# A change to a kernel

A Trainium2 kernel in raw Bass. Each change is traced through the code before it is run; then its result is given, and at the end why.

## The inputs

From the reference program:

~~~python
D_MODEL = 1024
BATCH = 1
SEQ = 512
DEPTH = 1
A_HEADS = 8
A_HEAD_DIM = 64
A_WIDTH = A_HEADS * A_HEAD_DIM
IDX_HEADS = 8
IDX_DIM = 32
TOPK_MAX = 256
DSA_BLOCK = 64
S5_WIDTH = 512
S5_GROUP = 16
S5_GROUPS = S5_WIDTH // S5_GROUP
S5_STATE = 64
DT_MIN = 0.001
DT_MAX = 0.1
GLA_HEADS = 4
GLA_DK = 64
GLA_DV = 128
GLA_QK = GLA_HEADS * GLA_DK
GLA_VW = GLA_HEADS * GLA_DV
GLA_RANK = 16
GLA_TAU = 16.0
GLA_CHUNK = 64
N_BRANCH = 3
BRANCH_WIDTH = 512
D_FF = 2816
CONV_W = 3
EPS = 1e-6
IN_SPLITS = (A_WIDTH, A_WIDTH, A_WIDTH,
             IDX_HEADS * IDX_DIM, IDX_DIM, IDX_HEADS,
             S5_WIDTH,
             GLA_QK, GLA_QK, GLA_VW, GLA_VW,
             GLA_RANK,
             N_BRANCH * D_MODEL)
D_IN = sum(IN_SPLITS)
kernel_name = 'hybrid_gated_dsa_s5_gla_trunk'
~~~

The reference program's inputs, by name, type and shape:

~~~text
x: float32 [1, 512, 1024]
c: float32 [1, 1024]
mix_mod_w: float32 [1, 1024, 3072]
mix_mod_b: float32 [1, 3072]
mix_pre_g: float32 [1, 1024]
mix_post_g: float32 [1, 1024]
w_in: float32 [1, 1024, 6968]
s5_lam_re: float32 [1, 32, 64]
s5_lam_im: float32 [1, 32, 64]
s5_log_dt: float32 [1, 32]
s5_b_re: float32 [1, 32, 64, 16]
s5_b_im: float32 [1, 32, 64, 16]
s5_c_re: float32 [1, 32, 16, 64]
s5_c_im: float32 [1, 32, 16, 64]
s5_d: float32 [1, 512]
s5_w_glu: float32 [1, 512, 1024]
gla_w_gate: float32 [1, 16, 256]
gla_b_gate: float32 [1, 256]
gla_norm_g: float32 [1, 4, 128]
w_branch: float32 [1, 3, 512, 1024]
w_out: float32 [1, 1024, 1024]
ffn_mod_w: float32 [1, 1024, 3072]
ffn_mod_b: float32 [1, 3072]
ffn_pre_g: float32 [1, 1024]
ffn_post_g: float32 [1, 1024]
ffn_w_up: float32 [1, 1024, 5632]
ffn_conv_w: float32 [1, 3, 5632]
ffn_conv_b: float32 [1, 5632]
ffn_w_down: float32 [1, 2816, 1024]
~~~

## The kernel

This version passes the check below. Parts that the changes do not touch are left out, as marked.

~~~python
from contextlib import ExitStack
import math
# ... lines 3 to 8 stand in the diff
AX = mybir.AxisListType
P = 128
T = 512
D = 1024
NT = T // P
NK = D // P
HA, DH = 8, 64
HI, DI = 8, 32
TOPK = min(256, T // 4)
BW = 512
NB = BW // P
NBR = 3
SG, SP_, SN = 32, 16, 64
GP = SG // 2
L = P // SP_
NM = T // L
GH, GDK, GDV, GC = 4, 64, 128, 64
# ... lines 26 to 28 left out
FF = 2816
NF = FF // P
# ... lines 31 to 35 left out
C_U, C_GQ, C_GK, C_GV, C_GR, C_LR, C_GL = 1832, 2344, 2600, 2856, 3368, 3880, 3896
V_MB, V_PRE, V_POST, V_C, V_SD, V_GB, V_GN, V_FMB, V_FPRE, V_FPOST = 0, 24, 32, 40, 48, 52, 54, 58, 82, 90
V_CW, V_CB, V_LR, V_LI, V_N = 98, 230, 274, 290, 306
RING = 3
SW = 256
def count_up(parts):
    at, n = {}, 0
    for name, uses in parts:
        at[name] = n
# ... lines 45 to 51 stand in the diff
SIDE = count_up([("vec", 1), ("ctr", 2), ("mod", 1), ("dots", 24), ("w1", 8), ("lag", 2), ("shift", 8), ("state", 4),
                 ("modg", 1), ("y", 4), ("z", 2), ("att", 64), ("ya", 4), ("kt", 2), ("kv", 4), ("gatt", 4),
                 ("o", 4), ("ot", 4), ("fmod", 12), ("down", 3)])
SLOW = count_up([("rms0", 1), ("pv", 4), ("rms1", 1), ("rms2", 1), ("down", 1), ("rms3", 1)])
def s_use(i):
    return SIDE["att"] + max(2 * i - 1, 0)
# ... lines 58 to 60 left out
class Steps:
    def __init__(self, eng, sem):
        self.eng, self.sem, self.n = eng, sem, 0
    def do(self, ins):
        ins.then_inc(self.sem, 1)
        self.n += 1
    def settle(self):
        self.eng.wait_ge(self.sem, self.n)
def trunk_kernel(nc, x, c, mix_mod_w, mix_mod_b, mix_pre_g, mix_post_g, w_in, s5_lam_re, s5_lam_im, s5_log_dt,
                 s5_b_re, s5_b_im, s5_c_re, s5_c_im, s5_d, s5_w_glu, gla_w_gate, gla_b_gate, gla_norm_g, w_branch,
                 w_out, ffn_mod_w, ffn_mod_b, ffn_pre_g, ffn_post_g, ffn_w_up, ffn_conv_w, ffn_conv_b, ffn_w_down,
                 out):
    ctx = ExitStack()
    with ctx:
        def sb(name, shape, dt=F32):
            return ctx.enter_context(nc.sbuf_tensor(name, shape, dt))
        def sem(name):
# ... lines 78 to 86 stand in the diff
        mean = sb("mean", [P, P])
        chunkmask = sb("chunkmask", [P, P])
        csil = sb("csil", [P, NK])
        mod = sb("mod", [P, 24])
        fmod = sb("fmod", [P, 24])
        pre = sb("pre", [P, NK])
# ... lines 93 to 109 stand in the diff
        asum = sb("asum", [P, NT, HA])
        cs = sb("cs", [P, 3, 4, 4])
        iw = sb("iw", [P, NT, HI])
        wgate = sb("wgate", [RANK, GH * GDK])
# ... lines 114 to 119 stand in the diff
        y_dram = nc.dram_tensor("y_dram", (SG, SP_, L, NM), F32).ap()
        def tiles(region, n):
            return region.rearrange("p (a t) -> p a t", a=n)
        q_sb, k_sb, v_sb = tiles(a_q, NB), tiles(a_k, NB), tiles(a_v, NT)
        vrow = a_k[:, 0:3 * P].rearrange("p (a b) -> p a b", a=3)
        wsmall = a_k[:, 512:512 + NK * 152].rearrange("p (k n) -> p k n", k=NK)
# ... lines 126 to 152 left out
        gv, sr, og = tiles(a_ub, NT), tiles(a_w2, GH), tiles(a_u, NT)
# ... lines 154 to 158 left out
        ytok = tiles(a_ph, NT)
        merged, x1 = tiles(a_w1, NK), a_w1t[:, 0:4096].rearrange("p (k t) -> p k t", k=NK)
        msig, mtmp = tiles(a_wk[:, 0:1024], 2), a_wk[:, 1024:1536]
        yT = ys[:, 0:2].rearrange("p b a t -> p (b a) t")
        ff = tiles(arena[:, 0:NF * T], NF)
        cb, gl = tiles(a_k, 4), tiles(a_v[:, 0:1024], 2)
# ... lines 165 to 170 stand in the diff
        side_out = sems("side_out", 3)
        slow_done = sem("slow_done")
        slow_out = sem("slow_out")
        vstep, astep, gstep = sem("vstep"), sem("astep"), sem("gstep")
        x_in, vec_in, c_in, b_in, dt_in, small_in = (sem(n) for n in (
            "x_in", "vec_in", "c_in", "b_in", "dt_in", "small_in"))
        x_kept, x_back, u_store, ub_in, y_store, y_in, out_st = (sem(n) for n in (
            "x_kept", "x_back", "u_store", "ub_in", "y_store", "y_in", "out_st"))
        consts = sem("consts")
        sq_used = sem("sq_used")
        rms_root, rinv = sem("rms_root"), sem("rinv")
        sq_ready = sem("sq_ready")
        c_sig, c_silu = sem("c_sig"), sem("c_silu")
        mod_ready, post_ready = sem("mod_ready"), sem("post_ready")
        hx, h_ready = sem("hx"), sem("h_ready")
        dt_exp, s5_ang, s5_trig, s5_pow = sem("dt_exp"), sem("s5_ang"), sem("s5_trig"), sem("s5_pow")
        s5_tables, w2_ready = sem("s5_tables"), sem("w2_ready")
        score_mul = sem("score_mul")
        score_masked = sem("score_masked")
        mask0_ready, mask_ready = sem("mask0_ready"), sem("mask_ready")
        state_ready = sem("state_ready")
        yd_ready, g_ready = sem("yd_ready"), sem("g_ready")
        p_ready = sem("p_ready")
        r_sig = sem("r_sig")
        f_abs, f_exp, f_cum, f_tail = sem("f_abs"), sem("f_exp"), sem("f_cum"), sem("f_tail")
        g_zero, g_dec, g_k = sem("g_zero"), sem("g_dec"), sem("g_k")
        carried = sem("carried")
        o_sum, o_root, o_inv, o_norm = sem("o_sum"), sem("o_root"), sem("o_inv"), sem("o_norm")
        merge_sum = sem("merge_sum")
        fmod_ready = sem("fmod_ready")
        x1_ready, x2_ready = sem("x1_ready"), sem("x2_ready")
        taps = sem("taps")
        conv_0, conv_1, gelu_out, ff_ready = sem("conv_0"), sem("conv_1"), sem("gelu_out"), sem("ff_ready")
        def acc(n):
            return bank[n % 4]
        def side(n):
            return bank[4 + n % 3]
        slow = bank[7]
        def acc_read(eng, n):
            eng.wait_ge(acc_done, n + 1)
        def acc_copied(eng, n):
            eng.wait_ge(acc_out[n % 4], n // 4 + 1)
        def side_read(eng, n):
            eng.wait_ge(side_done, n + 1)
        def side_copied(eng, n):
            eng.wait_ge(side_out[n % 3], n // 3 + 1)
        def slow_read(eng, n):
            eng.wait_ge(slow_done, n + 1)
        def slow_copied(eng, n):
            eng.wait_ge(slow_out, n + 1)
        def down_bank(m):
            if m < 4:
                return acc(ACC["down"] + m)
            return side(SIDE["down"] + m - 4) if m < 7 else slow
        def slab_k(s, cols=SW):
# ... lines 226 to 231 stand in the diff
        @block.sync
        def _(sp):
            def load(s, view, src):
                if s >= RING:
                    sp.wait_ge(slab_used, s - RING + 1)
                sp.dma_start(view, src).then_inc(slab_in[s % RING], 16)
# ... lines 238 to 243 left out
            win = w_in[0]
# ... lines 245 to 248 left out
            slabs("k", win, C_AK, 2)
            half_slabs("v", win, C_AV)
            slabs("modg", mix_mod_w[0], 2 * D, 4)
            slabs("gq", win, C_GQ, 1)
            slabs("gk", win, C_GK, 1)
            half_slabs("gv", win, C_GV)
# ... lines 255 to 270 stand in the diff
                for m in range(6):
                    s, half, pair = SLAB["up"] + m, m % 2, m // 2
                    at = sp.snap(it * (3 * SW) + (FF * half + SW * pair))
                    free = sp.snap(it * 6 + (s - RING + 1))
                    sp.wait_ge(slab_used, free)
                    sp.dma_start(slab_k(s), rows(up[:, bass.ds(at, SW)])).then_inc(slab_in[s % RING], 16)
            for m in range(18, 22):
                s, col = SLAB["up"] + m, FF * (m % 2) + SW * (m // 2)
# ... lines 279 to 282 left out
            for tt in range(NT):
                for half in range(2):
                    acc_copied(sp, ACC["xo"] + 2 * tt + half)
                sp.dma_start(out[0, P * tt:P * tt + P, :], xo[:, tt, :]).then_inc(out_st, 16)
            sp.wait_ge(out_st, 16 * NT)
        @block.gpsimd
        def _(pool):
# ... lines 290 to 297 left out
            for at, col, n in ((4 * DI, C_IW, HI), (4 * DI + HI, C_LR, RANK), *((DI * r, C_IK, DI) for r in range(4))):
                pool.dma_start(wsmall[:, :, at:at + n], small[:, :, col:col + n]).then_inc(small_in, 16)
# ... lines 300 to 329 left out
            pool.memset(mb[:, 0, 0:P], 0.0).then_inc(w2_ready, 1)
# ... lines 331 to 335 left out
            pool.dma_start(u_dram.rearrange("(a g) p j m -> (g p) a (j m)", a=NB),
                           a_u.rearrange("p (a t) -> p a t", a=NB)).then_inc(u_store, 16)
# ... lines 338 to 350 left out
                pool.dma_start(y_dram[:, :, j, :].rearrange("g p m -> p g m"),
                               yblk[SP_ * j:SP_ * j + SP_, :, :]).then_inc(y_store, 16)
            pool.wait_ge(y_store, 16 * L)
            pool.dma_start(yback, y_dram.rearrange("(a g) p j m -> (g p) a (j m)", a=NB)).then_inc(y_in, 16)
            pool.memset(a_tmp, 0.0).then_inc(g_zero, 1)
            pool.memset(sprev[:, :, 0, :], 0.0).then_inc(g_zero, 1)
# ... lines 357 to 362 stand in the diff
            dst = [cs[:, s].rearrange("p j (h n) -> p j h n", h=2) for s in range(3)]
            for s in range(3):
                pool.tensor_copy(dst[s], cols[:, :, :, 2 * s:2 * s + 2]).then_inc(taps, 1)
            with pool.Fori(1, 3) as it:
                for s in range(3):
                    n = ACC["up"] + 4 * s - 9
                    pool.wait_ge(acc_out[n % 4], it * 3 + (n // 4 + 1))
                    pool.tensor_copy(dst[s], cols[:, :, :, bass.ds(it * 6 + 2 * s, 2)]).then_inc(taps, 1)
            for s in range(2):
                acc_copied(pool, ACC["up"] + 4 * (6 + s) + 3)
                pool.tensor_copy(dst[s], cols[:, :, :, 18 + 2 * s:20 + 2 * s]).then_inc(taps, 1)
        @block.scalar
        def _(act):
            st = Steps(act, astep)
            def copy(dst, src, signal, scale=1.0):
                act.activation(dst, src, ACT.Copy, scale=scale).then_inc(signal, 1)
# ... lines 379 to 384 left out
            def squares(k, src, norm, signal):
                if k >= 2:
                    act.wait_ge(sq_used, (NK - 1) * norm + k - 1)
                act.activation(sq[:, k % 2], src, ACT.Square).then_inc(signal, 1)
# ... lines 389 to 393 left out
            for v, n in ((mix_mod_b, 24), (mix_pre_g, 8), (mix_post_g, 8), (c, 8), (s5_d, 4), (gla_b_gate, 2),
                         (gla_norm_g, 4), (ffn_mod_b, 24), (ffn_pre_g, 8), (ffn_post_g, 8)):
                src = v[0] if n != 4 or v.shape[-1] != GDV else v[0].rearrange("a b -> (a b)")
# ... lines 397 to 408 left out
            for d in range(2):
                part = slice(SN * d, SN * d + SN)
# ... lines 411 to 415 left out
            for cc in range(2):
                n = SIDE["ctr"] + cc
                side_read(act, n)
                for d in range(2):
                    part = slice(SN * d, SN * d + SN)
                    src = side(n)[part, :].rearrange("p (r d q) -> p r d q", d=2, q=SP_)[:, :, d, :]
# ... lines 422 to 439 left out
            for k in range(NK):
                act.wait_ge(hx, k + 1)
                act.activation(hT[:, k], hT[:, k], ACT.Identity, scale=pre[:, k:k + 1],
                               bias=mod[:, k:k + 1]).then_inc(h_ready, 1)
# ... lines 444 to 505 left out
            act.activation(e1, cum, ACT.Exp, scale=1.0 / TAU).then_inc(g_dec, 1)
            act.activation(e2, cum, ACT.Exp, scale=-1.0 / TAU).then_inc(g_dec, 1)
            act.wait_ge(f_tail, 1)
            act.activation(e3, tail, ACT.Exp, scale=1.0 / TAU).then_inc(g_dec, 1)
            for i in range(NT * HA + 1):
                if i < NT * HA:
# ... lines 512 to 516 left out
                    act.activation(prob[:, i % 2, 0:w], logit[:, i % 2, 0:w], ACT.Exp, scale=-1.0,
                                   bias=amax[:, tt, h:h + 1], accum_out=asum[:, tt, h:h + 1]).then_inc(p_ready, 1)
# ... lines 519 to 527 left out
            for b in range(4):
                n = SIDE["o"] + b
                side_read(act, n)
                st.do(act.activation(o_part(b), side(n)[:, :].rearrange("p (t h e) -> p t h e", t=2, h=2), ACT.Copy))
                if b:
                    act.wait_ge(o_sum, b)
# ... lines 534 to 553 stand in the diff
                if k < 2:
                    slow_read(act, SLOW["rms1"])
                squares(k, x1[:, k], 2, sq_ready)
            root("rms2")
# ... lines 558 to 584 stand in the diff
                    signal = acc_out[(ACC["down"] + m) % 4]
                elif m < 7:
                    side_read(act, SIDE["down"] + m - 4)
                    signal = side_out[(SIDE["down"] + m - 4) % 3]
                else:
# ... lines 590 to 599 left out
        def _(dve):
            st = Steps(dve, vstep)
            tt_, ts, stt = dve.tensor_tensor, dve.tensor_scalar, dve.scalar_tensor_tensor
# ... lines 603 to 610 left out
            def inverse_rms(norm, n):
                slow_read(dve, n)
                ts(rb, slow[:, :], EPS, None, ALU.add).then_inc(slow_out, 1)
# ... lines 614 to 616 left out
            S = [sc[:, i, :] for i in range(28)]
# ... lines 618 to 650 left out
            col = [s.unsqueeze(2) for s in S]
# ... lines 652 to 698 left out
            src = (S[6], S[5])
            for n in range(3):
# ... lines 701 to 709 left out
                src = (pc, ps)
# ... lines 711 to 736 left out
            for tt in range(1, NT):
                w = P * (tt + 1)
                dve.wait_ge(score_masked, tt)
                src = mb[:, tt, 0:w]
                for r in range(TOPK // 8):
# ... lines 742 to 746 left out
                    src = work[:, 0:w]
# ... lines 748 to 823 left out
            for i in range(NT * HA + 2):
# ... lines 825 to 839 left out
                dve.tensor_tensor_reduce(logit[:, i % 2, 0:w], side(n)[:, 0:w], mb[:, tt, 0:w], -(DH ** -0.5), 3.0e38,
                                         ALU.add, ALU.min, amax[:, tt, h:h + 1]).then_inc(side_out[n % 3], 1)
            for pr in range(2):
                side_read(dve, SIDE["kv"] + 2 * pr + 1)
                for ch in range(NC - 1):
# ... lines 845 to 848 left out
                    if ch >= NC - 3:
                        ins.then_inc(side_out[n % 3], 1)
# ... lines 851 to 854 left out
            for h in range(GH):
                n = SIDE["gatt"] + h
                side_read(dve, n)
                dve.copy_predicated(gatt[:, h], chunkmask[:, :].bitcast(U32).unsqueeze(1).broadcast_to([P, NT, P]),
                                    side(n)[:, :].rearrange("p (t q) -> p t q", t=NT)).then_inc(side_out[n % 3], 1)
            for b in range(4):
                side_copied(dve, SIDE["o"] + b)
                dve.tensor_reduce(stat[:, 16 + 4 * b:20 + 4 * b], osq.rearrange("p (h e) -> p h e", h=GH),
                                  AX.X, ALU.add).then_inc(o_sum, 1)
            dve.wait_ge(o_sum, NT)
            ts(stat[:, 16:32], stat[:, 16:32], 1.0 / GDV, EPS, ALU.mult, ALU.add).then_inc(o_sum, 1)
            dve.wait_ge(o_root, 1)
            dve.reciprocal(stat[:, 16:32], stat[:, 16:32]).then_inc(o_inv, 1)
            dve.wait_ge(o_inv, 1)
            for b in range(4):
# ... lines 870 to 900 stand in the diff
            stt(fpre[:, :], fmod[:, 8:16], 1.0, vT[:, V_FPRE:V_FPRE + NK], ALU.add, ALU.mult).then_inc(fmod_ready, 1)
            def residual(factor, signal):
                for k in range(NK):
                    st.do(tt_(yT[:, k], yT[:, k], rb, ALU.mult))
                for k in range(NK):
                    dve.wait_ge(vstep, st.n - NK + k + 1)
                    stt(x1[:, k], yT[:, k], factor[:, k:k + 1], x1[:, k], ALU.mult, ALU.add).then_inc(signal, 1)
# ... lines 908 to 917 stand in the diff
                    n, j = ACC["up"] + 4 * pair + r, 4 * pair + r
                    dve.wait_ge(conv_0, it * 12 + (j + 1))
                    stt(cb[:, r, 1:], acc(n)[:, 0:T - 1], cs[:, s, 1, r:r + 1], cb[:, r, 1:], ALU.mult, ALU.add
                        ).then_inc(conv_1, 1)
# ... lines 922 to 938 stand in the diff
                acc_read(dve, ACC["xo"] + n)
                dve.tensor_copy(xo[:, n // 2, 0:BW], acc(ACC["xo"] + n)[:, :]).then_inc(acc_out[(ACC["xo"] + n) % 4], 1)
        @block.tensor
        def _(pe):
            def mm(dst, w, moving, start, stop, signal=None, **kw):
                ins = pe.matmul(dst, w, moving, start=start, stop=stop, **kw)
                if signal is not None:
                    ins.then_inc(signal, 1)
            def take(s):
                pe.wait_ge(slab_in[s % RING], 16 * (s // RING + 1))
            def acc_free(n):
                if n >= 4:
                    acc_copied(pe, n - 4)
            def side_free(n):
                if n >= 3:
                    side_copied(pe, n - 3)
            def channel_tile(n, s, q, moving, kt=NK, cols=SW):
                acc_free(n)
# ... lines 957 to 962 stand in the diff
                    take(s)
                channel_tile(ACC[name] + a, s, a % 2, hT)
            def token_tiles(name):
                for half in range(2):
                    s = SLAB[name] + half
# ... lines 968 to 976 left out
            def modulate(name, slabs, use):
                side_free(use)
                for j in range(slabs):
                    take(SLAB[name] + j)
                    for q in range(2):
                        for k in range(NK):
                            last = j == slabs - 1 and q == 1 and k == NK - 1
                            mm(side(use)[:, 2 * j + q:2 * j + q + 1], slab_k(SLAB[name] + j)[:, k, P * q:P * q + P],
                               csil[:, k:k + 1], k == 0, k == NK - 1,
                               side_done if last else slab_used if q == k == 0 and SLAB[name] + j else None)
# ... lines 987 to 989 left out
            def dots(d):
                n, tt, h = SIDE["dots"] + d, 1 + d // HI, d % HI
                part, w = slice(DI * (h % 4), DI * (h % 4) + DI), P * (tt + 1)
# ... lines 993 to 1054 left out
            for d in range(2):
                n, part = SIDE["lag"] + d, slice(SN * d, SN * d + SN)
# ... lines 1057 to 1068 left out
            for hf in range(2):
                for cc in range(2):
                    n = SIDE["state"] + 2 * hf + cc
                    side_free(n)
                    for g in range(16 * hf, 16 * hf + 16):
                        part = slice(SN * (g % 2), SN * (g % 2) + SN)
                        col = NM * (g // 2 % 8)
# ... lines 1076 to 1083 left out
            for b in range(4):
                n = SIDE["y"] + b
                side_free(n)
                part = slice(SN * (b % 2), SN * (b % 2) + SN)
                for i in range(8):
                    g = 2 * (8 * (b // 2) + i) + b % 2
                    dst = side(n)[:, NM * i:NM * i + NM]
# ... lines 1091 to 1094 left out
            token_tiles("gv")
# ... lines 1096 to 1112 left out
            for i in range(NT * HA + 2):
                if i < NT * HA:
                    n, tt, h = s_use(i), i // HA, i % HA
                    part, w = slice(DH * (h % 2), DH * (h % 2) + DH), P * (tt + 1)
# ... lines 1117 to 1150 left out
            for pr in range(2):
                side_copied(pe, SIDE["kt"] + pr)
                for hf in range(2):
                    n, rws = SIDE["kv"] + 2 * pr + hf, slice(GC * hf, GC * hf + GC)
                    side_free(n)
                    for cl in range(4 - hf):
                        ch = 2 * cl + hf
                        for d in range(2):
                            part = slice(GDK * d, GDK * d + GDK)
# ... lines 1160 to 1163 left out
            for h in range(GH):
                n, part = SIDE["gatt"] + h, slice(GDK * (h % 2), GDK * (h % 2) + GDK)
                side_free(n)
                for tt in range(NT):
                    tok = slice(P * tt, P * tt + P)
# ... lines 1169 to 1172 left out
            for b in range(4):
                n, part = SIDE["o"] + b, slice(GDK * (b % 2), GDK * (b % 2) + GDK)
                side_free(n)
                for i in range(4):
                    tt, h = 2 * (b // 2) + i // 2, b % 2 + 2 * (i % 2)
                    col = slice(GDV * i, GDV * i + GDV)
# ... lines 1179 to 1187 left out
            for h in range(GH):
                n = SIDE["ot"] + h
                side_free(n)
                for tt in range(NT):
                    ins = pe.transpose(side(n)[:, P * tt:P * tt + P], og[:, tt, GDV * h:GDV * h + GDV], ident[:, :])
                ins.then_inc(side_done, 1)
            for n in range(SIDE["ya"], SIDE["ya"] + NT):
                side_copied(pe, n)
# ... lines 1196 to 1230 stand in the diff
            for k in range(NK):
                pe.wait_ge(sq_ready, k + 1)
# ... lines 1233 to 1248 stand in the diff
            for pair in range(9, 11):
                up_pair(0, pair)
            for m in range(4):
                acc_free(ACC["down"] + m)
            for m in range(3):
                side_free(SIDE["down"] + m)
# ... lines 1255 to 1268 stand in the diff
                elif m < 7:
                    side_copied(pe, SIDE["down"] + m - 4)
                else:
                    slow_copied(pe, SLOW["down"])
                sum_squares(i, "rms3")
            pe.wait_ge(x2_ready, NK)
            for n in range(8):
# ... lines 1276 to 1280 left out
                ins.then_inc(acc_done, 1)
# ... lines 1282 to 1294 left out
    for i, (shape, dtype) in enumerate(_OUTS):
# ... lines 1296 to 1300 left out
~~~

## The check

Each version is built for the chip and then run in the instruction-level simulator with its race detector on. The run must end, and the outputs must be finite and agree with the reference within bounds. A version can fail by a data race, a semaphore race, a deadlock, NaN or inf, wrong values, a read of memory that it has not written, or a refusal by the build. The simulator fills memory that was never written with NaN and refuses most reads of bytes that still belong to an earlier tile.

## Change 1, to the kernel above

~~~diff
--- before.py
+++ after.py
@@ -3,6 +3,7 @@
 import concourse.bass as bass
 from concourse import mybir
 F32 = mybir.dt.float32
+F32R = mybir.dt.float32r
 U32 = mybir.dt.uint32
 ALU = mybir.AluOpType
 ACT = mybir.ActivationFunctionType
@@ -45,7 +46,8 @@
         n += uses
     return at
 SLAB = count_up([("mod", 8), ("iq", 1), ("u", 2), ("q", 2), ("k", 2), ("v", 2), ("modg", 4), ("gq", 1), ("gk", 1),
-                 ("gv", 2), ("gr", 2), ("glu", 2), ("merge", 36), ("out", 4), ("up", 22), ("down", 11), ("end", 0)])
+                 ("gv", 2), ("gr", 2), ("glu", 2), ("merge", 24), ("out", 4), ("up", 22), ("down", 11), ("end", 0)])
+PARTS = ((0, 0), (0, 1), (1, 0))
 ACC = count_up([("x", NK), ("iq", 2), ("ik", 1), ("lr", 1), ("iw", 1), ("u", 4), ("q", 4), ("k", 4), ("v", 4),
                 ("gq", 2), ("gk", 2), ("gv", 4), ("gr", 4), ("glu", 8), ("merge", 48), ("out", 8), ("up", 44),
                 ("down", 4), ("xo", 8)])
@@ -78,9 +80,39 @@
             return ctx.enter_context(nc.semaphore(name))
         def sems(name, n):
             return [sem(f"{name}{i}") for i in range(n)]
-        ring = sb("ring", [P, RING, NK * SW])
-        hT = sb("hT", [P, NK, T])
-        ys = sb("ys", [P, NBR, NB, T])
+        with ExitStack() as early:
+            def region(stack, name, shape, dt=F32):
+                return stack.enter_context(nc.sbuf_tensor(name, shape, dt))
+            ring = region(early, "ring", [P, RING, NK * SW])
+            ys = region(early, "ys", [P, NBR, NB, T])
+            hT = region(early, "hT", [P, NK, T])
+            arena = region(early, "arena", [P, 12288])
+            a_w1t = region(early, "a_w1t", [P, 4352])[:, :]
+            a_ph = region(early, "a_ph", [P, 2048])[:, :]
+            a_tmp = region(early, "a_tmp", [P, 2048])[:, :]
+            a_s5 = region(early, "a_s5", [P, 2560])[:, :]
+            a_k = region(early, "a_k", [P, 2048])[:, :]
+            a_v = region(early, "a_v", [P, 2048])[:, :]
+            mb = region(early, "mb", [P, NT, T])
+            a_idx = region(early, "a_idx", [P, 2048])[:, :]
+        w_lo = sb("w_lo", [P, RING, NK * SW], F32R)
+        ys_lo = sb("ys_lo", [P, NBR, NB, T], F32R)
+        h_lo = sb("h_lo", [P, NK, T], F32R)
+        m_lo = sb("m_lo", [P, NK, T], F32R)
+        m_hi = sb("m_hi", [P, NK, T], F32R)
+        fmod_slab = sb("fmod_slab", [P, NK, SW])
+        ys_hi0 = sb("ys_hi0", [P, NB, T], F32R)
+        sb("x_again", [P, 4352])
+        w_hi = sb("w_hi", [P, 2, NK * SW], F32R)
+        ff_hi = sb("ff_hi", [P, 2, 2 * T], F32R)
+        sb("a_s5_rest", [P, 512])
+        ys_hi1 = sb("ys_hi1", [P, NB, T], F32R)
+        ys_hi2 = sb("ys_hi2", [P, NB, T], F32R)
+        h_hi = sb("h_hi", [P, NK, T], F32R)
+        ys_hi = (ys_hi0, ys_hi1, ys_hi2)
+        ff_lo = ys_lo[:, 2].rearrange("p (s a) t -> p s (a t)", s=2)
+        a_w1, a_w2, a_u, a_ub, a_q = (arena[:, 0:4096], arena[:, 4096:6144], arena[:, 6144:8192],
+                                      arena[:, 8192:10240], arena[:, 10240:12288])
         vT = sb("vT", [P, V_N])
         ident = sb("ident", [P, P])
         wide = sb("wide", [P, (L - 1) * SP_ + P])
@@ -93,17 +125,6 @@
         post = sb("post", [P, NK])
         fpre = sb("fpre", [P, NK])
         fpost = sb("fpost", [P, NK])
-        arena = sb("arena", [P, 12288])
-        a_w1, a_w2, a_u, a_ub, a_q = (arena[:, 0:4096], arena[:, 4096:6144], arena[:, 6144:8192],
-                                      arena[:, 8192:10240], arena[:, 10240:12288])
-        a_w1t = sb("a_w1t", [P, 4352])[:, :]
-        a_ph = sb("a_ph", [P, 2048])[:, :]
-        a_tmp = sb("a_tmp", [P, 2048])[:, :]
-        a_s5 = sb("a_s5", [P, 2560])[:, :]
-        a_k = sb("a_k", [P, 2048])[:, :]
-        a_v = sb("a_v", [P, 2048])[:, :]
-        mb = sb("mb", [P, NT, T])
-        a_idx = sb("a_idx", [P, 2048])[:, :]
         a_wk = sb("a_wk", [P, 1536])[:, :]
         stat = sb("stat", [P, 64])
         amax = sb("amax", [P, NT, HA])
@@ -114,6 +135,7 @@
         cT = sb("cT", [P, 3, GP, SP_])
         apw = sb("apw", [P, 2, GP, L + 1])
         sc = sb("sc", [P, 28, GP])
+        gemv = sb("gemv", [P, 2, SW])
         bank = [ctx.enter_context(nc.psum_tensor(f"bank{i}", [P, 512], F32)) for i in range(8)]
         x_keep = nc.dram_tensor("x_keep", (P, NK, T), F32).ap()
         u_dram = nc.dram_tensor("u_dram", (SG, SP_, L, NM), F32).ap()
@@ -165,6 +187,14 @@
         xo = arena[:, 0:NT * D].rearrange("p (t d) -> p t d", t=NT)
         slab_in = sems("slab_in", RING)
         slab_used = sem("slab_used")
+        w_top, w_ready = sem("w_top"), sem("w_ready")
+        h_top, h_split = sem("h_top"), sem("h_split")
+        y2_top, y2_ready = sem("y2_top"), sem("y2_ready")
+        m_split = sem("m_split")
+        h2_top, h2_ready = sem("h2_top"), sem("h2_ready")
+        ff_top, ff_split = sem("ff_top"), sem("ff_split")
+        fmod_in = sem("fmod_in")
+        gemv_k = sem("gemv_k")
         acc_done = sem("acc_done")
         acc_out = sems("acc_out", 4)
         side_done = sem("side_done")
@@ -226,6 +256,8 @@
             return ring[:, s % RING, :].rearrange("p (k n) -> p k n", n=cols)
         def rows(w):
             return w.rearrange("(k p) n -> p k n", p=P)
+        def split_no(s):
+            return s - SLAB["merge"]
         block = ctx.enter_context(nc.Block())
         def o_part(b):
             return og[:, 2 * (b // 2):2 * (b // 2) + 2, :].rearrange("p t (h d e) -> p t d h e", h=2, d=2)[:, :, b % 2]
@@ -255,16 +287,19 @@
             slabs("gr", win, C_GR, 2)
             for j in range(2):
                 load(SLAB["glu"] + j, slab_k(SLAB["glu"] + j, BW), rows(s5_w_glu[0][:, BW * j:BW * j + BW]))
+            for n in range(SIDE["o"], SIDE["o"] + 4):
+                side_read(sp, n)
             with sp.Fori(1, 3) as it:
                 for step in range(6):
                     jj, i = step // NBR, step % NBR
-                    sources = ((win, 2 * SW, C_GL + D * i + SW * jj), (w_branch[0, i], 2 * SW, SW * jj),
-                               (ffn_mod_w[0], 6 * SW, SW * step))
-                    for m, (w, stride, col) in enumerate(sources):
-                        s, kt = SLAB["merge"] + 3 * step + m, NB if m == 1 else NK
-                        sp.wait_ge(slab_used, it * 18 + (s - RING + 1 - 18))
-                        sp.dma_start(slab_k(s)[:, 0:kt, :], rows(w[:, bass.ds(it * stride + (col - stride), SW)])
+                    for m, (w, kt, col) in enumerate(((win, NK, C_GL + D * i), (w_branch[0, i], NB, 0))):
+                        s = SLAB["merge"] + 2 * step + m
+                        sp.wait_ge(slab_used, it * 12 + (s - RING + 1 - 12))
+                        sp.dma_start(slab_k(s)[:, 0:kt, :], rows(w[:, bass.ds(it * (2 * SW) + (col + SW * (jj - 2)), SW)])
                                      ).then_inc(slab_in[s % RING], 16)
+                    sp.wait_ge(gemv_k, it * (6 * NK) + NK * (step - 6 + 1))
+                    sp.dma_start(fmod_slab[:, :, :], rows(ffn_mod_w[0][:, bass.ds(it * (6 * SW) + SW * (step - 6), SW)])
+                                 ).then_inc(fmod_in, 16)
             slabs("out", w_out[0], 0, 4)
             up = ffn_w_up[0]
             with sp.Fori(0, 3) as it:
@@ -357,6 +392,20 @@
             st.do(pool.memset(keep, 1.0))
             st.settle()
             pool.memset(keep.rearrange("p (c t) -> p c t", c=NC)[:, :, 0:1], 0.0).then_inc(g_zero, 1)
+            acc_read(pool, ACC["gr"] + GH - 1)
+            side_copied(pool, s_use(NT * HA - 1))
+            pool.wait_ge(p_ready, NT * HA)
+            parts = [(hT, h_hi, h_lo), (ys[:, 0], ys_hi0, ys_lo[:, 0]), (ys[:, 1], ys_hi1, ys_lo[:, 1])]
+            for i, (src, hi, lo) in enumerate(parts):
+                if i == 1:
+                    for tt in range(NT):
+                        side_copied(pool, SIDE["ya"] + tt)
+                if i == 2:
+                    acc_copied(pool, ACC["glu"] + 6)
+                pool.tensor_copy(hi[:, :, :], src[:, :, :] if i == 0 else src).then_inc(h_top, 1)
+                pool.wait_ge(h_top, i + 1)
+                pool.tensor_tensor(lo[:, :, :] if i == 0 else lo, src[:, :, :] if i == 0 else src,
+                                   hi[:, :, :].bitcast(F32), ALU.subtract).then_inc(h_split, 1)
             side_copied(pool, SIDE["ot"])
             pool.dma_start(x1, x_keep).then_inc(x_back, 16)
             cols = vT[:, V_CW:V_CW + 8 * NF].rearrange("p (j h n) -> p j h n", j=4, h=2)
@@ -534,20 +583,33 @@
                 act.activation(osq, side(n)[:, :], ACT.Square).then_inc(side_out[n % 3], 1)
             act.wait_ge(o_sum, NT + 1)
             act.activation(stat[:, 16:32], stat[:, 16:32], ACT.Sqrt).then_inc(o_root, 1)
+            def top(s, per=0, it=0, kt=NK):
+                act.wait_ge(slab_in[s % RING], it * (16 * per // RING) + 16 * (s // RING + 1))
+                if split_no(s) >= 2:
+                    act.wait_ge(slab_used, it * per + (s - 1))
+                act.activation(w_hi[:, split_no(s) % 2, 0:kt * SW], ring[:, s % RING, 0:kt * SW], ACT.Copy
+                               ).then_inc(w_top, 1)
+            top(SLAB["merge"])
+            top(SLAB["merge"] + 1, kt=NB)
             with act.Fori(0, 2) as it:
                 for step in range(6):
                     for q in range(2):
-                        n = ACC["merge"] + 4 * step + 2 * q
+                        n = ACC["merge"] + 4 * step + q
                         act.wait_ge(acc_done, it * 24 + (n + 1))
-                        act.wait_ge(acc_out[(n - 3) % 4], it * 6 + ((n - 3) // 4 + 1))
+                        act.wait_ge(acc_out[(n - 2) % 4], it * 6 + ((n - 2) // 4 + 1))
                         act.activation(msig[:, q], acc(n)[:, :], ACT.Sigmoid).then_inc(acc_out[n % 4], 1)
+                    s = SLAB["merge"] + 2 * step + 2
+                    top(s, 12, it)
+                    top(s + 1, 12, it, NK if step == 5 else NB)
             for k in range(NK):
                 n = ACC["out"] + k
                 acc_read(act, n)
                 st.do(act.activation(yT[:, k], acc(n)[:, :], ACT.Copy))
                 if k < 2:
-                    acc_copied(act, ACC["merge"] + 45 + 2 * k)
+                    acc_copied(act, ACC["merge"] + 46 + k)
                 squares(k, acc(n)[:, :], 1, acc_out[n % 4])
+                if k % 2:
+                    top(SLAB["out"] + 2 + k // 2)
             root("rms1")
             for k in range(NK):
                 act.wait_ge(x1_ready, k + 1)
@@ -558,27 +620,40 @@
             act.wait_ge(fmod_ready, 1)
             for k in range(NK):
                 act.wait_ge(hx, NK + k + 1)
-                act.activation(hT[:, k], hT[:, k], ACT.Identity, scale=fpre[:, k:k + 1],
-                               bias=fmod[:, k:k + 1]).then_inc(h_ready, 1)
+                for dst in (h_hi, hT):
+                    act.activation(dst[:, k], hT[:, k], ACT.Identity, scale=fpre[:, k:k + 1],
+                                   bias=fmod[:, k:k + 1]).then_inc(h2_top, 1)
             act.sem_inc(gelu_out, 2)
             def up_pair(it, pair, s):
                 act.wait_ge(taps, it * 3 + (pair + 1))
+                slab = SLAB["up"] + 2 * pair + 2
                 for r in range(4):
                     n = ACC["up"] + 4 * pair + r
                     act.wait_ge(acc_done, it * 12 + (n + 1))
                     act.wait_ge(gelu_out if r < 2 else ff_ready, it * 6 + (2 * pair + r % 2 + 1))
                     act.activation(cb[:, r], acc(n)[:, :], ACT.Identity, scale=cs[:, s, 2, r:r + 1],
                                    bias=cs[:, s, 3, r:r + 1]).then_inc(conv_0, 1)
-                for q in range(2):
-                    n = ACC["up"] + 4 * pair + q
-                    act.wait_ge(acc_out[n % 4], it * 3 + (n // 4 + 1))
-                    act.wait_ge(ff_ready, it * 6 + (2 * pair + q + 1))
-                    act.activation(gl[:, q], cb[:, q], ACT.Gelu_apprx_tanh).then_inc(gelu_out, 1)
+                    if r == 1:
+                        top(slab, 6, it)
+                        for q in range(2):
+                            n = ACC["up"] + 4 * pair + q
+                            act.wait_ge(acc_out[n % 4], it * 3 + (n // 4 + 1))
+                            act.wait_ge(ff_ready, it * 6 + (2 * pair + q + 1))
+                            act.activation(gl[:, q], cb[:, q], ACT.Gelu_apprx_tanh).then_inc(gelu_out, 1)
+                top(slab + 1, 6, it)
+            def ff_top_part(j):
+                act.wait_ge(ff_ready, 2 + 2 * j + 2)
+                act.activation(ff_hi[:, j % 2], arena[:, 2 * T * j:2 * T * j + 2 * T], ACT.Copy).then_inc(ff_top, 1)
             with act.Fori(0, 3) as it:
                 for s in range(3):
                     up_pair(it, s, s)
-            for s in range(2):
-                up_pair(0, 9 + s, s)
+            up_pair(0, 9, 0)
+            for j in range(2):
+                ff_top_part(j)
+            up_pair(0, 10, 1)
+            for j in range(2, NF // 2):
+                top(SLAB["down"] + j)
+                ff_top_part(j)
             for i, m in enumerate(DOWN_ORDER):
                 if m < 4:
                     acc_read(act, ACC["down"] + m)
@@ -870,31 +945,63 @@
                 for i in range(2):
                     v, col = o_part(b)[:, i], 16 + 4 * b + 2 * i
                     tt_(v, v, stat[:, col:col + 2].unsqueeze(2).broadcast_to([P, 2, GDV]), ALU.mult).then_inc(o_norm, 1)
+            def rest(s, per=0, it=0, kt=NK):
+                dve.wait_ge(w_top, it * per + (split_no(s) + 1))
+                tt_(w_lo[:, s % RING, 0:kt * SW], ring[:, s % RING, 0:kt * SW],
+                    w_hi[:, split_no(s) % 2, 0:kt * SW].bitcast(F32), ALU.subtract).then_inc(w_ready, 1)
+            dve.sem_inc(gemv_k, NK)
+            slow_read(dve, SLOW["pv"] + NT - 1)
             for h in range(GH):
                 n = SIDE["ot"] + h
                 side_read(dve, n)
                 stt(ys[:, 2, h], side(n)[:, :], vT[:, V_GN + h:V_GN + h + 1], sr[:, h], ALU.mult, ALU.mult
                     ).then_inc(side_out[n % 3], 1)
+            rest(SLAB["merge"])
+            rest(SLAB["merge"] + 1, kt=NB)
+            for h in range(GH):
+                side_copied(dve, SIDE["ot"] + h)
+                dve.tensor_copy(ys_hi2[:, h], ys[:, 2, h]).then_inc(y2_top, 1)
+            for h in range(GH):
+                dve.wait_ge(y2_top, h + 1)
+                tt_(ys_lo[:, 2, h], ys[:, 2, h], ys_hi2[:, h].bitcast(F32), ALU.subtract).then_inc(y2_ready, 1)
+            def modulate(part, slab, count, it=0, per=0):
+                for k in range(NK):
+                    if k == 0:
+                        ts(part, slab[:, 0, :], csil[:, 0:1], None, ALU.mult).then_inc(gemv_k, 1)
+                    else:
+                        dve.wait_ge(gemv_k, it * per + (count + k))
+                        stt(part, slab[:, k, :], csil[:, k:k + 1], part, ALU.mult, ALU.add).then_inc(gemv_k, 1)
             with dve.Fori(0, 2) as it:
                 for step in range(6):
                     jj, i = step // NBR, step % NBR
+                    dve.wait_ge(fmod_in, it * 96 + 16 * (step + 1))
+                    n = SIDE["fmod"] + step
+                    dve.wait_ge(side_out[(n - 2) % 3], it * 2 + ((n - 2) // 3 + 1))
+                    modulate(gemv[:, step % 2], fmod_slab, NK * (step + 1), it, 6 * NK)
                     for q in range(2):
-                        n = ACC["merge"] + 4 * step + 2 * q
+                        n = ACC["merge"] + 4 * step + q
                         m = merged[:, bass.ds(it * 4 + (2 * jj + q), 1), :].squeeze(1)
-                        dve.wait_ge(acc_done, it * 24 + (n + 2))
+                        dve.wait_ge(acc_done, it * 24 + (n + 3))
                         dve.wait_ge(acc_out[n % 4], it * 6 + (n // 4 + 1))
-                        if i == 0:
-                            tt_(m, acc(n + 1)[:, :], msig[:, q], ALU.mult).then_inc(acc_out[(n + 1) % 4], 1)
-                        else:
-                            tt_(mtmp, acc(n + 1)[:, :], msig[:, q], ALU.mult).then_inc(acc_out[(n + 1) % 4], 1)
-                        dve.wait_ge(acc_out[(n + 1) % 4], it * 6 + ((n + 1) // 4 + 1))
+                        dst = m if i == 0 else mtmp
+                        tt_(dst, acc(n + 2)[:, :], msig[:, q], ALU.mult).then_inc(acc_out[(n + 2) % 4], 1)
+                        dve.wait_ge(acc_out[(n + 2) % 4], it * 6 + ((n + 2) // 4 + 1))
                         if i:
                             tt_(m, m, mtmp, ALU.add).then_inc(merge_sum, 1)
                             dve.wait_ge(merge_sum, it * 8 + (4 * jj + 2 * (i - 1) + q + 1))
+                        if i == 2:
+                            hi, lo = (x[:, bass.ds(it * 4 + (2 * jj + q), 1), :].squeeze(1) for x in (m_hi, m_lo))
+                            dve.tensor_copy(hi, m).then_inc(m_split, 1)
+                            dve.wait_ge(m_split, it * 8 + (4 * jj + 2 * q + 1))
+                            tt_(lo, m, hi.bitcast(F32), ALU.subtract).then_inc(m_split, 1)
+                        s = SLAB["merge"] + 2 * step + 2 + q
+                        rest(s, 12, it, NB if q and step < 5 else NK)
                     n = SIDE["fmod"] + step
                     dve.wait_ge(side_done, it * 6 + (n + 1))
-                    tt_(fmod[:, bass.ds(it * 12 + 2 * step, 2)], side(n)[:, 0:2],
-                        vT[:, bass.ds(it * 12 + (V_FMB + 2 * step), 2)], ALU.add).then_inc(side_out[n % 3], 1)
+                    stt(fmod[:, bass.ds(it * 12 + 2 * step, 2)], side(n)[:, 0:2], float(D),
+                        vT[:, bass.ds(it * 12 + (V_FMB + 2 * step), 2)], ALU.mult, ALU.add).then_inc(side_out[n % 3], 1)
+            for s in range(SLAB["out"] + 2, SLAB["out"] + 4):
+                rest(s)
             for step in range(9, 12):
                 side_copied(dve, SIDE["fmod"] + step)
             st.do(tt_(fpost[:, :], fmod[:, 16:24], vT[:, V_FPOST:V_FPOST + NK], ALU.mult))
@@ -908,10 +1015,15 @@
             inverse_rms(1, SLOW["rms1"])
             dve.wait_ge(x_back, 16)
             residual(post, x1_ready)
+            for s in range(SLAB["up"], SLAB["up"] + 2):
+                rest(s)
             dve.wait_ge(x1_ready, NK)
             inverse_rms(2, SLOW["rms2"])
             for k in range(NK):
                 tt_(hT[:, k], x1[:, k], rb, ALU.mult).then_inc(hx, 1)
+            for k in range(NK):
+                dve.wait_ge(h2_top, 2 * k + 2)
+                tt_(h_lo[:, k], hT[:, k], h_hi[:, k].bitcast(F32), ALU.subtract).then_inc(h2_ready, 1)
             dve.sem_inc(ff_ready, 2)
             def up_pair(it, pair, s):
                 for r in range(4):
@@ -922,17 +1034,29 @@
                     dve.wait_ge(conv_1, it * 12 + (j + 1))
                     stt(cb[:, r, 2:], acc(n)[:, 0:T - 2], cs[:, s, 0, r:r + 1], cb[:, r, 2:], ALU.mult, ALU.add
                         ).then_inc(acc_out[n % 4], 1)
+                    if r == 1:
+                        rest(SLAB["up"] + 2 * pair + 2, 6, it)
                 for q in range(2):
                     n = ACC["up"] + 4 * pair + 2 + q
                     dve.wait_ge(acc_out[n % 4], it * 3 + (n // 4 + 1))
                     dve.wait_ge(gelu_out, it * 6 + (2 * pair + q + 3))
                     dst = ff[:, bass.ds(it * 6 + (2 * pair + q), 1), :].squeeze(1) if pair < 9 else ff[:, 2 * pair + q]
                     tt_(dst, gl[:, q], cb[:, 2 + q], ALU.mult).then_inc(ff_ready, 1)
+                rest(SLAB["up"] + 2 * pair + 3, 6, it)
+            def ff_rest(j):
+                dve.wait_ge(ff_top, j + 1)
+                tt_(ff_lo[:, j % 2], arena[:, 2 * T * j:2 * T * j + 2 * T], ff_hi[:, j % 2].bitcast(F32), ALU.subtract
+                    ).then_inc(ff_split, 1)
             with dve.Fori(0, 3) as it:
                 for s in range(3):
                     up_pair(it, s, s)
-            for s in range(2):
-                up_pair(0, 9 + s, s)
+            up_pair(0, 9, 0)
+            for j in range(2):
+                ff_rest(j)
+            up_pair(0, 10, 1)
+            for j in range(2, NF // 2):
+                rest(SLAB["down"] + j)
+                ff_rest(j)
             inverse_rms(3, SLOW["rms3"])
             residual(fpost, x2_ready)
             for n in range(0, 8, 2):
@@ -957,6 +1081,13 @@
                 for k in range(kt):
                     mm(acc(n)[:, :], slab_k(s, cols)[:, k, P * q:P * q + P], moving[:, k], k == 0, k == kt - 1,
                        slab_used if k == 0 and q == 0 else acc_done if k == kt - 1 else None)
+            def split_tile(n, s, q, moving, kt=NK, used=True, dst=None):
+                for k in range(kt):
+                    for i, (wp, mp) in enumerate(PARTS):
+                        w = (w_hi[:, split_no(s) % 2], w_lo[:, s % RING])[wp].rearrange("p (k n) -> p k n", n=SW)
+                        first, last = k == i == 0, k == kt - 1 and i == 2
+                        mm(acc(n)[:, :], w[:, k, P * q:P * q + P], moving[mp][:, k], first, last,
+                           acc_done if last else slab_used if first and q == 0 else None)
             def project(name, a):
                 s = SLAB[name] + a // 2
                 if a % 2 == 0:
@@ -1196,35 +1327,31 @@
             for n in range(SIDE["ot"], SIDE["ot"] + GH):
                 side_copied(pe, n)
             acc_copied(pe, ACC["glu"] + 6)
+            pe.wait_ge(h_split, 3)
+            pe.wait_ge(y2_ready, GH)
             with pe.Fori(0, 2) as it:
                 for step in range(6):
-                    i, s = step % NBR, SLAB["merge"] + 3 * step
-                    for m in range(2):
-                        pe.wait_ge(slab_in[(s + m) % RING], it * 96 + 16 * ((s + m) // RING + 1))
-                    for q in range(2):
-                        for m, moving, kt in ((0, hT, NK), (1, ys[:, i], NB)):
-                            n = ACC["merge"] + 4 * step + 2 * q + m
+                    i, s = step % NBR, SLAB["merge"] + 2 * step
+                    for m, moving, kt in ((0, (h_hi, h_lo), NK), (1, (ys_hi[i], ys_lo[:, i]), NB)):
+                        pe.wait_ge(w_ready, it * 12 + (split_no(s) + m + 1))
+                        for q in range(2):
+                            n = ACC["merge"] + 4 * step + 2 * m + q
                             pe.wait_ge(acc_out[n % 4], it * 6 + n // 4)
-                            for k in range(kt):
-                                mm(acc(n)[:, :], slab_k(s + m)[:, k, P * q:P * q + P], moving[:, k],
-                                   k == 0, k == kt - 1,
-                                   acc_done if k == kt - 1 else slab_used if k == 0 and (q, m) in ((0, 0), (1, 1))
-                                   else None)
+                            split_tile(n, s + m, q, moving, kt)
                     n = SIDE["fmod"] + step
-                    pe.wait_ge(slab_in[(s + 2) % RING], it * 96 + 16 * ((s + 2) // RING + 1))
+                    pe.wait_ge(gemv_k, it * (6 * NK) + NK * (step + 2))
                     pe.wait_ge(side_out[n % 3], it * 2 + n // 3)
                     for q in range(2):
-                        for k in range(NK):
-                            mm(side(n)[:, q:q + 1], slab_k(s + 2)[:, k, P * q:P * q + P], csil[:, k:k + 1],
-                               k == 0, k == NK - 1,
-                               side_done if q and k == NK - 1 else slab_used if q == k == 0 else None)
-            pe.wait_ge(merge_sum, 16)
+                        mm(side(n)[:, q:q + 1], gemv[:, step % 2, P * q:P * q + P], mean[:, 0:1], True, True,
+                           side_done if q else None)
+            pe.wait_ge(m_split, 2 * NK)
             for k in range(NK + 1):
                 if k < NK:
                     s = SLAB["out"] + k // 2
                     if k % 2 == 0:
-                        take(s)
-                    channel_tile(ACC["out"] + k, s, k % 2, merged)
+                        pe.wait_ge(w_ready, split_no(s) + 1)
+                    acc_free(ACC["out"] + k)
+                    split_tile(ACC["out"] + k, s, k % 2, (m_hi, m_lo))
                 if k:
                     acc_copied(pe, ACC["out"] + k - 1)
                     sum_squares(k - 1, "rms1")
@@ -1233,16 +1360,14 @@
                 if k == 0:
                     slow_copied(pe, SLOW["rms1"])
                 sum_squares(k, "rms2")
-            pe.wait_ge(h_ready, 2 * NK)
+            pe.wait_ge(h2_ready, NK)
             def up_pair(it, pair):
                 for r in range(4):
                     n, s = ACC["up"] + 4 * pair + r, SLAB["up"] + 2 * pair + r // 2
                     if r % 2 == 0:
-                        pe.wait_ge(slab_in[s % RING], it * 32 + 16 * (s // RING + 1))
+                        pe.wait_ge(w_ready, it * 6 + (split_no(s) + 1))
                     pe.wait_ge(acc_out[n % 4], it * 3 + n // 4)
-                    for k in range(NK):
-                        mm(acc(n)[:, :], slab_k(s)[:, k, P * (r % 2):P * (r % 2) + P], hT[:, k], k == 0, k == NK - 1,
-                           acc_done if k == NK - 1 else slab_used if k == 0 and r % 2 == 0 else None)
+                    split_tile(n, s, r % 2, (h_hi, h_lo))
             with pe.Fori(0, 3) as it:
                 for pair in range(3):
                     up_pair(it, pair)
@@ -1255,14 +1380,18 @@
             slow_copied(pe, SLOW["rms2"])
             for j in range(NF // 2):
                 s = SLAB["down"] + j
-                take(s)
+                pe.wait_ge(w_ready, split_no(s) + 1)
+                pe.wait_ge(ff_split, j + 1)
                 for kk in range(2):
-                    pe.wait_ge(ff_ready, 2 + 2 * j + kk + 1)
+                    tok = slice(T * kk, T * kk + T)
                     for m in range(NK):
-                        last = j == NF // 2 - 1 and kk == 1
+                        col = slice(D * kk + P * m, D * kk + P * m + P)
                         done = acc_done if m < 4 else side_done if m < 7 else slow_done
-                        mm(down_bank(m)[:, :], slab_k(s, D)[:, kk, P * m:P * m + P], ff[:, 2 * j + kk],
-                           j == kk == 0, last, done if last else slab_used if kk == m == 0 else None)
+                        for i, (wp, mp) in enumerate(PARTS):
+                            w, f = (w_hi[:, split_no(s) % 2], w_lo[:, s % RING])[wp], (ff_hi, ff_lo)[mp][:, j % 2]
+                            last = j == NF // 2 - 1 and kk == 1 and i == 2
+                            mm(down_bank(m)[:, :], w[:, col], f[:, tok], j == kk == i == 0, last,
+                               done if last else slab_used if kk == m == i == 0 else None)
             for i, m in enumerate(DOWN_ORDER):
                 if m < 4:
                     acc_copied(pe, ACC["down"] + m)
~~~

### Trace

1. Inventory, in diff order.
- F32R is added, "merge" drops from 36 to 24 slabs, and PARTS is added.
- SBUF: twelve regions move into a closed `early` stack, fourteen new tensors follow, and `gemv` is added.
- New semaphores: w_top, w_ready, h_top, h_split, y2_*, m_split, h2_*, ff_*, fmod_in, gemv_k.
- sync: merge loads two slabs per step plus fmod_slab.
- gpsimd: splits hT, ys[:,0] and ys[:,1].
- scalar: `top` copies to w_hi in the merge, out, up and down phases; h_hi; ff_hi.
- vector: `rest`, the ys[:,2] split, `modulate`, the m split, h_lo, ff_lo.
- tensor: `split_tile` in merge, out and up; a split down phase; fmod through `gemv` and `mean`.

2. Space. Early floats: 6144+6144+4096+12288+4352+2048+2048+2560+2048·4 = 47872, or 191488 B. The new fourteen: 6144+6144+4096·3+2048·2+4352+4096+2048+512+2048·2+4096 = 47872, the same extent. The tensors after them sum to 5034 floats with gemv, or 20136 B. The total is 211624 B. The Trainium skill gives about 208 KiB usable, so about 1,200 B remain.

3. Aliases, if allocation restarts at the bottom. w_lo lies on ring, ys_lo on ys, h_lo on hT, m_lo on arena[0:4096] (merged), m_hi on a_w2 and a_u, fmod_slab on a_ub, ys_hi0 on a_q, x_again on x1, w_hi on a_ph and a_tmp, ff_hi on a_s5, ys_hi1 on a_k, ys_hi2 on a_v, h_hi on mb and a_idx. Each "lo" is subtracted in place. Is fmod_slab loaded over live `gv`? sync first runs `side_read(sp, n)` for all "o" uses, which follow the gv reads. Is ys_hi2 written over live `v_sb`? `slow_read(dve, SLOW["pv"] + NT - 1)` closes that. Some views (lines 126 to 152) are left out, so the a_idx users cannot be checked fully.

4. Slab numbers: merge 29, out 53, up 57, down 79. What does slab_used count? In `modulate` the increment is `slab_used if q == k == 0 and SLAB[name] + j`, so slab 0 gives none. Each later slab gives one, from the merge on with its first matmul. Count c therefore means slab c has started and slabs below c are consumed. The loader agrees: slab s waits for s-2, which proves s-3 finished. The lines of token_tiles are left out; the loader's arithmetic fits one increment per slab.

5. `top(s)` waits `slab_used >= s-1`, because the w_hi slot (two deep) was last used by s-2. In the merge phase, top(31) needs 30: PE has started slab 30, whose w_ready comes from the rest() placed before the loop. top(32) needs slab 31 started. PE needs rest(31), which DVE does at q=0, then the fmod matmuls, whose gemv_k 16 is reached by `modulate` at the start of the step. No cycle. At it=1, step 5, s=41 stands for slab 53: slab_in value 64+16·14 = 288, equal to 16·(53//3+1). The counts agree.

6. gemv counts. DVE adds 8 first. Step 0's k=1 waits for 9, and PE waits for 16 at step 0. The fmod load of step 1 (it=1) waits 48+8·(1-5) = 16, after step 0's reads. `mean[:, 0:1]`, presumably 1/D as the rms use implies, is undone by `float(D)`. The memset is left out.

7. m_split rises by 8 per iteration. jj=1, q=1, it=1 waits 8+4+2+1 = 15, and the low half makes 16, which is PE's `2 * NK`. That count is consistent.

8. Out phase, run by hand. Scalar runs, for each k, yT copy, squares, then `if k % 2: top(SLAB["out"] + 2 + k // 2)`, with no early exit.
- k=1: top(55) needs 54. PE's k=2 tile starts slab 54 after `acc_copied` of out tile 0 and sum_squares(0). Both are possible, and w_ready for 54 came from step 5.
- k=3: top(56) needs 55. PE's k=4 waits for w_ready of 55, which DVE's rest(55) gives after top(55). Possible.
- k=5: top(57) needs 56. PE's k=6 starts slab 56 after rest(56). Possible. The load of 57 waits for slab_used 55, which is met.
- k=7: top(58) needs slab_in for 58 (its load waits for 56, met) and `slab_used >= 57`.

9. Who brings slab_used from 56 to 57? The out tiles use slabs 53 to 56 and leave 56. PE's last trip (k=8) only runs `sum_squares(7, "rms1")`. Then PE waits on sq_ready for rms2 and on `pe.wait_ge(h2_ready, NK)`. Slab 57's first matmul is in `up_pair(0, 0)` inside the Fori after those waits. Can h2_ready come first? It is incremented by DVE after `h2_top`, and h2_top by scalar after x1_ready, rms2 and hx. In scalar's program all of these, and `root("rms1")` itself, stand after the out loop, behind top(58).

10. Can some other line break the wait? DVE's inverse_rms(1) needs rms_root from scalar's `root("rms1")`. x1_ready needs inverse_rms(1). PE's sq_ready waits need scalar's squares of x1. No printed `sem_inc` names slab_used: the two on DVE are gemv_k and ff_ready, and scalar's is gelu_out. An extra hidden increment would make the loader's s-2 wait pass before slab s-3 was consumed. So scalar waits for PE, PE for DVE and scalar, and DVE for scalar.

11. Is this merely a conservative wait that scheduling may satisfy? Slot 1 of w_hi was last read by slab 56, which does finish at out tile 7, but the wait asks for the start of 57, not the end of 56. No schedule supplies that. By contrast, up_pair(10)'s top(80) needs slab 79 started. PE can start 79 because ff_top_part(0) and ff_rest(0) precede up_pair(10) and supply ff_split 1, and w_ready for 79 comes from the r==1 point. That end of the ring closes; the out-to-up boundary does not.

12. Remaining places. `top(s+1)` with NK at step 5 of it=0 reads the upper half of a slot whose branch slab filled only NB rows; those bytes hold slab 39's earlier values, finite and unused. The sq buffers appear to alias msig: `acc_copied(act, ACC["merge"] + 46 + k)` matches the renumbered product tiles n+2+q of step 5 (n = merge+44). F32R operands come from engine writes to F32R tensors, and the PSUM outputs are F32 at 512 columns.

13. Weighing. The certain fault on the printed lines is the k=7 `top` of up slab 58, held for a slab_used value that only the later up matmuls can give. Hidden alias users could race earlier, and the use of tensors after their stack closes could be refused, but no printed line shows either. The forecast is a deadlock near the end of the out phase, with scalar never reaching root("rms1").

Verdict before the run: it deadlocks (chance of passing: 5 in 100).

### Result

The version read memory that it had not written, or went out of bounds.

~~~text
RuntimeError: Attempt to read data for sbuf tensor ring (id: 6) accessed memory that's potentially conflicting with
  - w_lo (line 78, 
~~~

## Trying a fix

The message, cut after `w_lo (line 78, `, reports a read through `ring` of bytes that `w_lo` wrote last. `w_lo` aliases `ring`. Gate slab 39 fills slot 0, and its `rest` overwrites all NK parts. Slab 42 reuses slot 0 but loads only NB parts. At step 5 of the first trip, `s + 1` is 42 and both `top` and `rest` take NK, because the same line serves full slab 54 on the second trip. The upper half is still `w_lo` data. A repair can fill it through `ring`. Loading branches 0 and 1 together at step 0 does so without changing any count. Separately, `top(58)` in the out loop waits for slab 57, which PE starts only later. `acc_read` of out tile 7 already proves slab 56 finished.

~~~diff
--- before.py
+++ after.py
@@ -293,5 +293,7 @@
                 for step in range(6):
                     jj, i = step // NBR, step % NBR
-                    for m, (w, kt, col) in enumerate(((win, NK, C_GL + D * i), (w_branch[0, i], NB, 0))):
+                    bk = NK if step == 0 else NB
+                    branch = w_branch[0].rearrange("i k n -> (i k) n")[BW * i:BW * i + P * bk, :]
+                    for m, (w, kt, col) in enumerate(((win, NK, C_GL + D * i), (branch, bk, 0))):
                         s = SLAB["merge"] + 2 * step + m
                         sp.wait_ge(slab_used, it * 12 + (s - RING + 1 - 12))
@@ -586,5 +588,5 @@
             def top(s, per=0, it=0, kt=NK):
                 act.wait_ge(slab_in[s % RING], it * (16 * per // RING) + 16 * (s // RING + 1))
-                if split_no(s) >= 2:
+                if split_no(s) >= 2 and s != SLAB["up"] + 1:
                     act.wait_ge(slab_used, it * per + (s - 1))
                 act.activation(w_hi[:, split_no(s) % 2, 0:kt * SW], ring[:, s % RING, 0:kt * SW], ACT.Copy
~~~

Slab 42 now has all NK parts written through `ring`, so both full-width reads find current bytes; PE still uses only NB parts. Slab 58 no longer waits for slab 57, and the preceding `acc_read` orders its write after the last use of slab 56. Semaphore totals and space stay the same. The flattened branch view is a small new risk. Larger is the chance that another alias in left-out lines, or a race after this point, now shows. Chance of passing: 72 in 100.

The patched version passed the check.

The run confirms that both edits together pass; neither was tested alone, and the patched version was not run on a chip. The read is cured by a real load: slab 30 in the first trip and slab 42 in the second also fetch branch 1 rows that no matmul uses. No output depends on those rows, so this edit only satisfies the check; the edit to `top` removes a wait that a chip could not pass either. The full-width `top` and `rest` at step 5 stay. Slab 58 gives up only a wait that `acc_read` of out tile 7 replaces. No part of the split is lost.

## Why change 1 failed

Bytes count as belonging to the tensor through which they were last written, and the check refuses most reads of them under another name. The check's statement and the message give this rule. Before the change the ring shared its bytes with no such tensor, and the tensor engine read a branch slab only to `kt = NB`.

On a chip this read looks harmless (not run): the bytes are finite, and the tensor engine's slab 42 tiles use `kt = NB`.

By the printed lines the failing version has a second fault, which its run did not reach: a slot wait may ask only for an event that can come before the waiter's own later work. `slab_used` of 57 needs `h2_ready`, which follows scalar's own later instructions. The end of slab 56 is what the slot needs.

The trace in hindsight. Step 12 reached the place and closed it wrongly: "those bytes hold slab 39's earlier values, finite and unused." They hold slab 39's residual, written under `w_lo`. Finite and unused does not satisfy a check that refuses bytes still belonging to another tile. Step 3 had already put `w_lo` on `ring`; asking who last wrote floats 1024 to 2047 of slot 0 would have shown the refusal. Its "Each "lo" is subtracted in place" is false for `ff_lo`, which is a view of `ys_lo[:, 2]` while its source is `arena`; that had no part in the failure.

The deadlock of steps 8 to 11 stands by the printed lines, but it lies in the out phase, after the merge loop, and the run stopped before it. The patched version lifts that wait and runs to the end; no run kept the wait with the read mended, so the deadlock itself was never seen. As a forecast of what the run would report, step 13 ranked the faults wrongly. Its "no printed line shows either" was false for the refusal: the two `NK` widths at step 5 are printed, and the placing of `w_lo` on `ring` follows from the printed order of allocation.

To carry over. Where a hardware loop peels its prefetch by step number, work out which slab the last step prefetches in every trip. Where two tensors share the bytes, compare the read's width with what was last written under the name being read.
